# A change to a kernel

A Trainium2 kernel in raw Bass. Each change is traced through the code before it is run; then its result is given, and at the end why.

## The inputs

From the reference program:

~~~python
D_MODEL = 1024
BATCH = 1
SEQ = 256
DEPTH = 1
HEAD_DIM = 64
DILATED_GROUPS = ((128, 1), (512, 4), (2048, 16))
N_DIL = len(DILATED_GROUPS)
HEADS_PER_GROUP = 8
N_ATTN_HEADS = N_DIL * HEADS_PER_GROUP
ATTN_WIDTH = N_ATTN_HEADS * HEAD_DIM
ATTN_OUT_WIDTH = HEADS_PER_GROUP * HEAD_DIM
ATTN_BLOCK = 128
N_REL_BUCKETS = 32
REL_MAX_DISTANCE = 2048
D_INNER = 2 * D_MODEL
SSM_HEAD_DIM = 64
N_SSM_HEADS = D_INNER // SSM_HEAD_DIM
N_SSM_GROUPS = 4
HEADS_PER_SSM_GROUP = N_SSM_HEADS // N_SSM_GROUPS
D_STATE = 128
CONV_WIDTH = 4
SSD_CHUNK = 128
XBC_WIDTH = D_INNER + 2 * N_SSM_GROUPS * D_STATE
N_BRANCHES = 2
D_FF = -(-8 * D_MODEL // (3 * 256)) * 256
IN_PROJ_WIDTH = 3 * ATTN_WIDTH + D_INNER + XBC_WIDTH + N_SSM_HEADS + N_BRANCHES * D_MODEL
EPS = 1e-6
DEPTH_2 = 4
GRID_W = 64
CTX_LEN = 256
N_MIXERS = 3
D_FF_2 = 4 * D_MODEL
GLA_HEADS = 4
GLA_KEY_DIM = D_MODEL // 2
GLA_VAL_DIM = D_MODEL
GLA_DK = GLA_KEY_DIM // GLA_HEADS
GLA_DV = GLA_VAL_DIM // GLA_HEADS
def setup_inputs(seed=0):
    out = dict(first_inputs(seed))
    for name, value in second_inputs(seed + 1).items():
        if name != "x":
            out[name + "_2"] = value
    return out
def setup_inputs(seed=0):
    import zlib
    import numpy as np
    out = dict(_drawn_inputs(seed))
    spreads = {}
    factors = {'norm1_w': 2.782,
     'conv_b': 3.427,
     'ssm_norm_w': 4.72,
     'norm2_w': 3.795,
     'g_norm_mix_2': 5.091,
     'g_norm_mlp_2': 3.401,
     'gla_b_g_2': 4.261,
     'gla_g_head_2': 8.0,
     'conv_b_pw1_2': 43.289,
     'conv_b_dw_2': 37.326,
     'conv_ln_g_2': 43.538,
     'conv_ln_b_2': 178.795,
     'conv_b_pw2_2': 64.0,
     'attn_g_q_2': 28.379,
     'attn_g_k_2': 25.991,
     'd_skip': 2.9}
    for name, (base, spread) in spreads.items():
        noise = np.random.default_rng([zlib.crc32(name.encode()), seed]).standard_normal(out[name].shape)
        drawn = base * np.exp(spread * noise) if base else spread * noise
        out[name] = __import__('jax').numpy.asarray(drawn.astype(out[name].dtype))
    for name, factor in factors.items():
        out[name] = (out[name] * factor).astype(out[name].dtype)
    return out
~~~

## The kernel

This version passes the check below. Parts that the changes do not touch are left out, as marked.

~~~python
from contextlib import ExitStack
import numpy as np
import concourse.bass as bass
from concourse import mybir
F32 = mybir.dt.float32
F32R = mybir.dt.float32r
ALU = mybir.AluOpType
ACT = mybir.ActivationFunctionType
AX = mybir.AxisListType
P = 128
D = 1024
KC = D // P
S = 256
# ... lines 14 to 21 left out
HD = 64
# ... lines 23 to 39 left out
GH = 4
DV = 256
GCH = 64
TAPS = 31
PADT = TAPS // 2
TAPS_BESIDE = 11
# ... lines 46 to 53 left out
VEC, NVEC = layout([
    ("norm1", KC), ("norm2", KC), ("final", KC), ("conv_w", 4 * XC), ("conv_b", XC), ("dskip", DI // P),
# ... lines 56 to 106 left out
class Role:
    def __init__(self, eng, sems):
        self.eng, self.sems, self.n = eng, sems, {}
    def value(self, key):
        return self.n.get(key, 0)
    def next(self, name, k=1, key=None):
        key = key or "w " + name
        self.n[key] = self.n.get(key, 0) + k
        return self.sems[name], self.value(key)
    def made(self, name, k=1):
        self.n["m " + name] = self.n.get("m " + name, 0) + k
        return self.sems[name], k
    def answered(self, made, taken):
        return self.sems[taken], self.value("m " + made)
    def own(self, name):
        return self.sems[name], self.value("m " + name)
SEMS = (["raw_loaded%d" % i for i in range(RAW)] + [
    "params_loaded", "x_loaded", "rel_table", "rel_stored", "rel_loaded0", "rel_loaded1", "wg2_loaded",
# ... lines 125 to 131 stand in the diff
    "toend_in", "toend_exp", "toend_ready", "state_ready", "state_taken", "cb_ready", "cb_taken",
    "spread_ready", "gap_ready", "decay_ready", "spread_exp", "mix_ready", "y_ready", "y_taken",
    "zg_ready", "z_ready", "zlog_ready", "cum_ready", "expb_ready", "gaps_ready", "kd_exp", "kd_ready",
    "kdt_ready", "kdt_taken", "att_ready", "att_taken", "s_ready", "s_taken", "o_ready", "o_taken", "osq_ready",
    "ot_ready", "ot_taken", "tap_product", "tap_summed", "dw_partial", "dw_ready", "mean_summed", "mean_ready", "mean_taken", "centred", "ln_ready",
    "diag_ready", "head_squares", "heads_summed", "qstat_read", "qn_ready", "rot_ready", "rot_taken"])
def unit_plan():
    u = []
    def run(what, n):
        u.extend((what, k) for k in range(n))
# ... lines 142 to 145 left out
    run("xbc", 12)
# ... lines 147 to 154 left out
    for i in range(LAYERS):
# ... lines 156 to 161 left out
        elif i % 3 == 1:
# ... lines 163 to 188 left out
def mod_beside(what, k):
    if what in ("q", "k", "v"):
        return 0, ("q", "k", "v").index(what) * 6 + k
    if what == "xbc" and k < 6:
# ... lines 193 to 212 left out
def place(nc, ctx):
    b = Buffers()
    def sb(stack, name, shape, dt=F32):
        return stack.enter_context(nc.sbuf_tensor(name, shape, dt))
    b.vec = sb(ctx, "vec", [P, NVEC])
# ... lines 218 to 228 left out
    b.sg = [sb(ctx, f"sg{i}", [P, T2]) for i in range(2)]
    b.small = sb(ctx, "small", [P, 64])
    with ExitStack() as one:
        b.xn1 = [sb(one, f"xn1{n}", [P, KC, S], F32R) for n in ("hi", "lo")]
        b.attn_out = sb(one, "attn_branch_out", [P, KC, S])
        with ExitStack() as st:
            b.ao = [sb(st, f"ao{n}", [P, 4, S], F32R) for n in ("hi", "lo")]
            b.qk = sb(st, "qk", [P, 2 * AW // P, S])
            b.v = sb(st, "v", [P, 2, AW])
            b.rel = sb(st, "rel", [BUCKETS, 384 * (1 + NG)])
            b.relb = sb(st, "relb", [BUCKETS, NG * GROUP_HEADS])
            b.reltab = sb(st, "reltab", [GROUP_HEADS, NG, 384])
            b.bias = [sb(st, f"bias{i}", [P, NG, S]) for i in range(2)]
            b.logits = [sb(st, f"logits{i}", [P, NG, S]) for i in range(2)]
            b.turned = [sb(st, f"turned{i}", [P, 6, P]) for i in range(2)]
        b.y = sb(one, "y", [P, DI // P, S])
# ... lines 245 to 252 stand in the diff
            b.state1 = sb(st, "state1", [P, SSM_G, 512])
            b.bt = sb(st, "bt", [P, SSM_G, P])
            b.cbm = sb(st, "cbm", [P, SSM_G, P])
            b.gap = [sb(st, f"gap{i}", [P, 4, P]) for i in range(2)]
        with ExitStack() as st:
            b.big = [sb(st, f"big{n}", [P, DI // P, S], F32R) for n in ("hi", "lo")]
            b.ssm_out = sb(st, "ssm_branch_out", [P, KC, S])
    b.xn = [sb(ctx, f"xn{n}", [P, KC, T2], F32R) for n in ("hi", "lo")]
    with ExitStack() as st:
        b.hid = [sb(st, f"hid{n}", [P, KC, T2], F32R) for n in ("hi", "lo")]
    with ExitStack() as st:
# ... lines 264 to 273 left out
        b.gs2 = [[b.sg[i][:, j * DV:(j + 1) * DV] for j in range(2)] for i in range(2)]
    with ExitStack() as st:
# ... lines 276 to 278 left out
        b.tap = [sb(st, f"tap{i}", [P, T2]) for i in range(4)]
# ... lines 280 to 300 left out
def loads(nc, b, dram, R, sp):
    sp.dma_start(b.vec[:], dram["vec"]).then_inc(R.sems["params_loaded"], 16)
# ... lines 303 to 320 left out
def products(nc, b, R, pe, ring):
# ... lines 322 to 332 left out
    def unit(x, t, kc=KC, k0=0, tokens_out=False, fresh=False, single=False):
        s = g["unit"] % SPL
        pe.wait_ge(*R.next("lo_ready"))
        for c in range(1 if single else 2):
# ... lines 337 to 353 left out
            last.then_inc(*R.made("chunk_ready", both))
            g["chunks"] += both
        g["unit"] += 1
    def slow_unit(x, t):
        s = g["unit"] % SPL
        pe.wait_ge(*R.next("lo_ready"))
        for c in range(2):
            R.next("chunk_taken")
            pe.wait_ge(R.sems["chunk_taken"], g["chunks"] - 1)
            for k in range(KC):
                last = three(bank[2 + c][:, 0:t], [w[s][:, k, c * P:(c + 1) * P] for w in (b.whi, b.wlo)],
                             [h[:, k, 0:t] for h in x], k == 0, k == KC - 1)
                if k == KC - 1:
                    last.then_inc(*R.made("chunk_ready"))
# ... lines 368 to 415 left out
    last.then_inc(*R.made("rel_rows"))
    norm_sum(S)
    stage(6, b.xn1, S, fresh=True)
    stage(6, b.xn1, S)
    stage(6, b.xn1, S, tokens_out=True)
    pe.wait_ge(R.sems["chunk_taken"], 2 * at["attn_branch"])
# ... lines 422 to 435 left out
    before = R.n["w part_lo"]
# ... lines 437 to 464 left out
    stage(4, b.ao, S, kc=4, fresh=True)
    stage(12, b.xn1, S)
    stage(1, b.xn1, S, tokens_out=True)
    for ct in range(2):
        for gr in range(SSM_G):
            if gr == 0 and ct == 0:
                pe.wait_ge(R.sems["chunk_taken"], 2 * at["z"])
            if ct * SSM_G + gr >= 2:
                pe.wait_ge(*R.next("xs_taken"))
            for c in range(4):
                last = nc.tensor.transpose(bank[4 + gr % 2][:, c * P:(c + 1) * P],
                                           b.xbc[:, gr * 4 + c, ct * P:(ct + 1) * P], ident)
# ... lines 477 to 482 left out
    for gr in range(SSM_G):
        last = nc.tensor.transpose(bank[7][:, gr * P:(gr + 1) * P], b.xbc[:, 16 + gr, 0:P], ident)
# ... lines 485 to 493 left out
    def spread_sums(n):
# ... lines 495 to 497 left out
        elif n >= 10:
# ... lines 499 to 504 left out
    for ct in range(2):
        if ct:
            pe.wait_ge(*R.next("cb_taken"))
        for gr in range(SSM_G):
            last = mm(bank[4][:, gr * P:(gr + 1) * P], b.xbc[:, 16 + gr, ct * P:(ct + 1) * P],
                      b.xbc[:, 20 + gr, ct * P:(ct + 1) * P], start=True, stop=True)
# ... lines 511 to 531 left out
        norm_sum(S, n=4)
    stage(4, b.big, S, fresh=True)
    stage(4, b.big, S, k0=KC, fresh=True)
    stage(8, b.xn1, S)
    stage(4, b.big, S, fresh=True)
    norm_sum(S)
    for p, n in enumerate((8, 8, 6)):
        stage(n, b.xn1, S, fresh=(p == 0))
        stage(4, b.big, S, kc=n, fresh=True)
# ... lines 541 to 577 left out
        pe.wait_ge(R.sems["chunk_taken"], 2 * at[("gla_qk", i // 3)])
# ... lines 579 to 582 left out
        pe.wait_ge(R.sems["chunk_taken"], 2 * at[("gla_r", i // 3)])
# ... lines 584 to 641 left out
        pe.wait_ge(R.sems["chunk_taken"], 2 * at[("gla_out", i // 3)])
# ... lines 643 to 649 left out
    def attention():
# ... lines 651 to 707 left out
        pe.wait_ge(R.sems["chunk_taken"], 2 * at["att_out"])
# ... lines 709 to 715 left out
        turned_before, parts_before = R.value("w turned_taken"), R.value("w part_lo")
# ... lines 717 to 735 left out
    for i in range(LAYERS):
# ... lines 737 to 740 left out
        elif i % 3 == 1:
# ... lines 742 to 748 left out
def splits_and_functions(nc, b, R, act, ring):
    fn = nc.scalar.activation
# ... lines 751 to 755 left out
    def split():
# ... lines 757 to 759 left out
        if u >= SPL:
            act.wait_ge(*R.next("chunk_ready", 2, "hl_free"))
        nc.scalar.copy(b.whi[u % SPL][:], b.raw[pos % RAW][:]).then_inc(*R.made("hi_ready"))
        g["unit"] += 1
    def part(dst, src=None, width=None, by_chunk=None):
# ... lines 765 to 767 left out
            act.wait_ge(R.sems["chunk_taken"], by_chunk)
        src = b.part[g["part"] % 4][:, 0:width] if src is None else src
        nc.scalar.copy(dst, src).then_inc(*R.made("part_hi"))
        g["part"] += 1
    def chunk():
        act.wait_ge(*R.next("chunk_ready", 1, "evac"))
    def room():
        act.wait_ge(R.sems["chunk_taken"], R.value("evac") + (-2))
# ... lines 776 to 784 left out
    def bank_of(c):
        return bank[2 * (g["taken"] % SPL) + c]
    def square(c, src, t):
        if c == 2 or c >= 4:
            act.wait_ge(*R.next("square_summed"))
        fn(b.part[c % 2][:, 0:t], src, ACT.Square).then_inc(*R.made("square_ready"))
    def squares(src, t, n=KC):
        act.wait_ge(*R.next("norm_input"))
        act.wait_ge(R.sems["part_lo"], R.value("m part_hi"))
        for c in range(n):
            square(c, src(c), t)
    def taken_squares(t):
        def body(k):
            for c in range(2):
                R.n["evac"] += 1
                act.wait_ge(R.sems["chunk_taken"], R.value("evac"))
                square(2 * k + c, b.x[:, 2 * k + c, 0:t], t)
        return body
    def rstd(t, width):
# ... lines 804 to 806 left out
        fn(b.rstd[:, 0:t], bank[4][:, 0:t], ACT.Ln, bias=b.small[:, 63:64], scale=1.0 / width) \
            .then_inc(*R.made("stat_read"))
        act.wait_ge(*R.own("stat_read"))
        fn(b.rstd[:, 0:t], b.rstd[:, 0:t], ACT.Exp, scale=-0.5).then_inc(*R.made("rstd_ready"))
# ... lines 811 to 814 left out
    act.wait_ge(R.sems["dve_step"], 1)
    cv = VEC["c"][0]
    fn(b.small[:, 0:16], b.vec[:, cv:cv + 16], ACT.Sigmoid).then_inc(*R.made("gate_ready"))
# ... lines 818 to 823 left out
    def exponent(n):
        act.wait_ge(*R.next("neg_max"))
        nk = P * (n % 2 + 1)
        fn(b.logits[n % 2][:, :, 0:nk], b.logits[n % 2][:, :, 0:nk], ACT.Exp, bias=b.small[:, 20 + n % 2:21 + n % 2],
           accum_out=b.small[:, 24 + n % 2:25 + n % 2]).then_inc(*R.made("exp_ready"))
    for n in range(2 * GROUP_HEADS):
        exponent(n)
        act.wait_ge(*R.next("recip_ready"))
        nk = P * (n % 2 + 1)
        fn(b.logits[n % 2][:, :, 0:nk], b.logits[n % 2][:, :, 0:nk], ACT.Copy,
           scale=b.small[:, 28 + n % 2:29 + n % 2]).then_inc(*R.made("probs_ready"))
        if n % 4 == 1 and n > 1:
            part(b.ao[0][:, n // 4 - 1, :], width=S)
# ... lines 837 to 849 stand in the diff
    fn(b.dt[:, 7, 0, :], b.vec[:, al:al + SSM_HEADS], ACT.Exp).then_inc(*R.made("act_step"))
    ab = b.dt[:, 1, :, :]
    fn(ab, ab, ACT.Exp, scale=-1.0).then_inc(*R.made("act_step"))
    act.wait_ge(*R.own("act_step"))
    fn(ab, ab, ACT.Ln, bias=1.0).then_inc(*R.made("dt_log"))
    act.wait_ge(*R.next("toend_in"))
    fn(b.dt[:, 6, 0, :], b.dt[:, 6, 0, :], ACT.Exp).then_inc(*R.made("toend_exp"))
    for n in range(16):
        act.wait_ge(*R.next("gap_ready"))
        fn(b.gap[n % 2][:], b.gap[n % 2][:], ACT.Exp).then_inc(*R.made("decay_ready"))
        if n >= 8:
            fn(b.part[n % 2][:], bank[5 + n % 2][:], ACT.Exp).then_inc(*R.made("spread_exp"))
    def gates(k):
        for c in range(2):
            chunk()
            room()
            fn(b.sg[c][:, 0:S], bank_of(c)[:, 0:S], ACT.Sigmoid).then_inc(*R.made("gate_ready"))
# ... lines 867 to 883 left out
    for n in (8, 8, 6):
        def ffn(k):
            chunk()
            room()
            fn(b.sg[0][:, 0:S], bank_of(0)[:, 0:S], ACT.Sigmoid).then_inc(*R.made("gate_ready"))
            R.n["evac"] += 1
            part(b.big[0][:, k, :], width=S, by_chunk=R.value("evac"))
# ... lines 891 to 896 left out
    def wide_gates(t):
        def body(k):
            for c in range(2):
                chunk()
                room()
                fn(b.sg[c][:, 0:t], bank_of(c)[:, 0:t], ACT.Sigmoid).then_inc(*R.made("gate_ready"))
        return body
    def gla(i, t):
        last_layer = i == LAYERS - 1
        def log_gate(h, d):
            z, ab, eb, enb, cum = decay_buffers(b, h, d)
            act.wait_ge(*R.next("z_ready"))
            fn(ab, z, ACT.Abs).then_inc(*R.made("act_step"))
            act.wait_ge(*R.own("act_step"))
            fn(ab, ab, ACT.Exp, scale=-1.0).then_inc(*R.made("act_step"))
            act.wait_ge(*R.own("act_step"))
            fn(ab, ab, ACT.Ln, bias=1.0).then_inc(*R.made("zlog_ready"))
        def decays(h, d):
            z, ab, eb, enb, cum = decay_buffers(b, h, d)
            act.wait_ge(*R.next("cum_ready"))
            fn(eb, cum, ACT.Exp, scale=1.0 / 16).then_inc(*R.made("expb_ready"))
            fn(enb, cum, ACT.Exp, scale=-1.0 / 16).then_inc(*R.made("expb_ready"))
            act.wait_ge(*R.next("gaps_ready"))
            fn(z, z, ACT.Exp, scale=1.0 / 16).then_inc(*R.made("kd_exp"))
        def turned(h, d):
            act.wait_ge(*R.next("kdt_ready"))
            nc.scalar.copy(turned_keys(b, h, d), bank[5][:].rearrange("p (a t) -> p a t", t=P)) \
                .then_inc(*R.made("kdt_taken"))
        def output_norm(h, half):
            act.wait_ge(*R.next("o_ready"))
            at = 4 * h + 2 * half
            for tt in range(2):
                fn(b.modrow[:], bank[6 + half][:, tt * DV:(tt + 1) * DV], ACT.Square,
                   accum_out=b.small[:, at + tt:at + tt + 1]).then_inc(*R.made("act_step"))
                act.wait_ge(*R.own("act_step"))
            fn(b.small[:, 16 + at:18 + at], b.small[:, at:at + 2], ACT.Ln, bias=b.small[:, 63:64], scale=1.0 / DV) \
                .then_inc(*R.made("act_step"))
            act.wait_ge(*R.own("act_step"))
            fn(b.small[:, 32 + at:34 + at], b.small[:, 16 + at:18 + at], ACT.Exp, scale=-0.5) \
                .then_inc(*R.made("osq_ready"))
        def output_gate(k, c):
            chunk()
            fn(b.silu[:, 2 * k + c, 0:t], bank[2 + c][:, 0:t], ACT.Sigmoid).then_inc(*R.made("gate_ready"))
        def gated_parts(c, n, waits):
            for fc in range(c, c + n):
                act.wait_ge(*R.next("ot_taken", waits if fc == c else 1))
                nc.scalar.copy(b.xn[0][:, fc, 0:t], b.silu[:, fc, 0:t]).then_inc(*R.made("part_hi"))
# ... lines 944 to 987 left out
    def conv():
        def glu(k):
# ... lines 990 to 992 left out
            bg = VEC["pw1_b"][0] + KC + k
            fn(b.sg[0][:], bank_of(1)[:], ACT.Sigmoid, bias=b.vec[:, bg:bg + 1]).then_inc(*R.made("gate_ready"))
            act.wait_ge(R.sems["chunk_taken"], R.value("evac") - 1)
            for j in range(TAPS_BESIDE):
                tap = TAPS - TAPS_BESIDE + j
                if j != 5 and (j >= 4 or k):
                    act.wait_ge(*R.next("tap_summed"))
                w = VEC["dw_w"][0] + k * TAPS + tap
                fn(b.tap[(k * TAPS_BESIDE + j) % 4][:].rearrange("p (s t) -> p s t", s=2),
                   b.u[:, k, :, tap:tap + S], ACT.Copy, scale=b.vec[:, w:w + 1]).then_inc(*R.made("tap_product"))
        stage(8, glu)
        act.wait_ge(*R.next("mean_ready"))
        fn(b.nmean[:], bank[5][:], ACT.Copy, scale=1.0 / D).then_inc(*R.made("mean_taken"))
        squares(lambda c: b.dw[:, c, :], T2)
        rstd(T2, D)
        for c in range(KC):
            act.wait_ge(*R.next("ln_ready"))
            fn(b.sg[c % 2][:], b.dw[:, c, :], ACT.Sigmoid).then_inc(*R.made("gate_ready"))
            part(b.xn[0][:, c, :], width=T2)
        stage(4, taken_squares(T2))
    def attention():
        def head_rstd(u):
            for n, c in enumerate(HEADS_OF_BLOCK[u]):
# ... lines 1016 to 1018 left out
                fn(b.sg[n][:], bank[4 + n][:], ACT.Ln, bias=b.small[:, 63:64], scale=1.0 / HD) \
                    .then_inc(*R.made("qstat_read"))
                act.wait_ge(*R.own("qstat_read"))
                fn(b.sg[n][:], b.sg[n][:], ACT.Exp, scale=-0.5).then_inc(*R.made("rstd_ready"))
        def head_squares(u):
            if u:
                head_rstd(u - 1)
            for n, c in enumerate(HEADS_OF_BLOCK[u]):
                R.n["evac"] += 1
                act.wait_ge(R.sems["chunk_taken"], R.value("evac"))
                fn(b.part[n][:], b.aqk[:, c, :], ACT.Square).then_inc(*R.made("head_squares"))
            if not HEADS_OF_BLOCK[u]:
                R.n["evac"] += 2
        def exponent(n):
            nk = T2 if PAIR_STEPS[n][1] < 2 else S
            act.wait_ge(*R.next("neg_max"))
            for odd in range(2):
                col = 2 * (n % 2) + odd
                fn(b.prob[n % 2][odd][:, 0:nk], bank[SCORE_BANKS[n % 2][odd]][:, 0:nk], ACT.Exp,
                   bias=b.small[:, 20 + col:21 + col], scale=HD ** -0.5,
                   accum_out=b.small[:, 24 + col:25 + col]).then_inc(*R.made("exp_ready"))
        def diagonal(n):
            act.wait_ge(*R.next("recip_ready"))
            o = CST["ident"][0]
            for odd in range(2):
                col = 28 + 2 * (n % 2) + odd
                fn(b.diag[n % 2][odd][:], b.cst[:, o:o + P], ACT.Copy, scale=b.small[:, col:col + 1]) \
# ... lines 1046 to 1058 left out
    for i in range(LAYERS):
# ... lines 1060 to 1067 left out
        elif i % 3 == 1:
# ... lines 1069 to 1073 left out
        def hidden(k):
            for c in range(2):
                chunk()
                room()
                fn(b.sg[c][:, 0:t], bank_of(c)[:, 0:t], ACT.Relu).then_inc(*R.made("gate_ready"))
            for c in range(2):
                n = R.value("evac") + (c - 1)
# ... lines 1081 to 1084 left out
def halves_and_mixes(nc, b, R, pool, ring, dram):
# ... lines 1086 to 1093 left out
    def sum_squares(t, n=KC):
        total = b.part[2][:, 0:t]
        for c in range(1, n):
            pool.wait_ge(*R.next("square_ready", 2 if c == 1 else 1))
            if c > 1:
                pool.wait_ge(*R.own("square_summed"))
            tt(total, b.part[c % 2][:, 0:t], b.part[0][:, 0:t] if c == 1 else total, ALU.add) \
# ... lines 1101 to 1110 left out
    for h in range(GROUP_HEADS):
# ... lines 1112 to 1114 left out
        pool.dma_start(b.bias[h % 2][:], window).then_inc(R.sems[f"rel_loaded{h % 2}"], 16)
# ... lines 1116 to 1119 left out
    for n in range(16):
# ... lines 1121 to 1123 left out
        if ct:
            pool.wait_ge(*R.next("spread_exp"))
            last = tt(b.part[2 + n % 2][:].rearrange("p (h t) -> p h t", h=4),
                      b.part[n % 2][:].rearrange("p (h t) -> p h t", h=4),
                      b.xbc[:, 20 + gr:21 + gr, P:2 * P].to_broadcast([P, 4, P]), ALU.mult)
# ... lines 1129 to 1139 left out
    for i in range(LAYERS):
# ... lines 1141 to 1144 left out
            pool.wait_ge(R.sems["chunk_taken"], 2 * at[("gla_g1", i // 3)])
# ... lines 1146 to 1148 left out
        elif i % 3 == 1:
            for k in range(KC):
                for j in range(1, TAPS_BESIDE):
                    n = k * TAPS_BESIDE + j
                    pool.wait_ge(*R.next("tap_product", 2 if j == 1 else 1))
                    if j > 1:
                        pool.wait_ge(*R.own("tap_summed"))
                    elif k:
                        pool.wait_ge(*R.own("dw_ready"))
                    tt(b.taps[:], b.tap[n % 4][:], b.tap[(n - 1) % 4][:] if j == 1 else b.taps[:], ALU.add) \
                        .then_inc(*R.made("tap_summed"))
                pool.wait_ge(*R.next("dw_partial"))
                pool.wait_ge(*R.own("tap_summed"))
                tt(b.dw[:, k, :], b.dw[:, k, :], b.taps[:], ALU.add).then_inc(*R.made("dw_ready"))
                if k:
                    pool.wait_ge(*R.own("dw_ready"))
                    if k > 1:
                        pool.wait_ge(*R.own("mean_summed"))
                    tt(b.nmean[:], b.dw[:, k, :], b.dw[:, 0, :] if k == 1 else b.nmean[:], ALU.add) \
# ... lines 1168 to 1171 left out
            pool.wait_ge(R.sems["chunk_taken"], 2 * at["att_k"] + 2)
# ... lines 1173 to 1178 left out
def vectors(nc, b, R, dve, ring):
    ttn, sct, stt, cp = nc.vector.tensor_tensor, nc.vector.tensor_scalar, nc.vector.scalar_tensor_tensor, \
# ... lines 1181 to 1184 left out
    def vec(name, c=0, w=1):
        o = VEC[name][0]
        if isinstance(c, int):
            return b.vec[:, o + c:o + c + w]
        return b.vec[:, bass.ds(c + o, w)]
    def cst(name):
        return b.cst[:, CST[name][0]:CST[name][0] + CST[name][1]]
    def at_chunk(buf, c):
        if isinstance(c, int):
            return buf[:, c, :]
        return buf[:, bass.ds(c, 1), :].rearrange("p a t -> p (a t)")
    def step(ins):
        ins.then_inc(*R.made("dve_step"))
        dve.wait_ge(*R.own("dve_step"))
    def split():
        u = g["unit"]
        dve.wait_ge(*R.next("hi_ready"))
        ttn(b.wlo[u % SPL][:], b.raw[blocks[u] % RAW][:], b.whi[u % SPL][:], ALU.subtract).then_inc(*R.made("lo_ready"))
# ... lines 1203 to 1211 left out
    def chunk():
        dve.wait_ge(*R.next("chunk_ready"))
    def bank_of(c):
        return bank[2 * (g["taken"] % SPL) + c]
# ... lines 1216 to 1235 left out
    def take_mods(layer, k, n, sums):
        dve.wait_ge(R.sems["mod_ready"], MODU * layer + k + n)
        m = b.mod[layer % 2][:].rearrange("p (m s) -> p m s", s=2)
        ttn(m[:, 2 * k:2 * (k + n), :], sums[:, UC + 4 * k:UC + 4 * (k + n)].rearrange("p (m s) -> p m s", s=2),
            vec("b_mod", layer * MODC + 2 * k, 2 * n).unsqueeze(2).to_broadcast([P, 2 * n, 2]), ALU.add) \
            .then_inc(*R.made("mod_taken"))
        if k + n == MODU:
            dve.wait_ge(*R.own("mod_taken"))
            for which, name in enumerate(("g_mix", "g_mlp")):
                sc = m[:, (1 + 3 * which) * KC:(2 + 3 * which) * KC, :]
                stt(b.modg[layer % 2][:].rearrange("p (n c s) -> p n c s", n=2, s=2)[:, which, :, :], sc, 1.0,
                    vec(name, layer * KC, KC).unsqueeze(2).to_broadcast([P, KC, 2]), ALU.add, ALU.mult) \
                    .then_inc(*R.made("dve_step"))
            dve.wait_ge(*R.own("dve_step"))
    def take_to(buf, t, off=0, reverse=False, scale=None):
        def body(k):
            for c in range(2):
                chunk()
                dst, src = at_chunk(buf, k * 2 + (off + c)), bank_of(c)[:, 0:t]
# ... lines 1255 to 1257 left out
                if scale is None:
                    cp(dst, src).then_inc(*R.made("chunk_taken"))
                else:
                    sct(dst, src, scale, None, ALU.mult).then_inc(*R.made("chunk_taken"))
# ... lines 1262 to 1264 left out
    def settle():
        step(cp(b.small[:, 61:62], b.small[:, 63:64]))
    def norm1(name, dst=None):
# ... lines 1268 to 1270 left out
        for c in range(KC):
            if dst is None:
                stt(part(S), b.x[:, c, 0:S], vec(name, c), b.rstd[:, 0:S], ALU.mult, ALU.mult) \
                    .then_inc(*R.made("part_ready"))
            else:
                stt(dst[:, c, 0:S], b.x[:, c, 0:S], vec(name, c), b.rstd[:, 0:S], ALU.mult, ALU.mult) \
                    .then_inc(*R.made("dve_step"))
    step(nc.vector.memset(b.small[:], EPS))
    dve.wait_ge(R.sems["params_loaded"], 64)
    dve.wait_ge(*R.next("gate_ready"))
    step(nc.vector.memset(b.cond[:], 0.0))
    ttn(b.cond[:, :, 0:2], vec("c", 0, 16).rearrange("p (k s) -> p k s", s=2),
        b.small[:, 0:16].rearrange("p (k s) -> p k s", s=2), ALU.mult).then_inc(*R.made("cond_ready"))
    split()
    dve.wait_ge(*R.next("rel_rows"))
    for gr in range(NG):
        last = ttn(b.reltab[:, gr, :], bank[5 + gr][0:GROUP_HEADS, 0:384],
                   b.rel[0:GROUP_HEADS, 384 * (gr + 1):384 * (gr + 2)], ALU.add)
# ... lines 1289 to 1291 left out
    stage(6, take_to(b.qk, S, reverse=True))
    stage(6, take_to(b.qk, S, off=12))
    def take_v(k):
        for c in range(2):
            chunk()
            dst = b.v[:, c, k * UC:(k + 1) * UC] if isinstance(k, int) else b.v[:, c, bass.ds(k * UC, UC)]
            cp(dst, bank_of(c)[:, 0:UC]).then_inc(*R.made("chunk_taken"))
    stage(6, take_v)
    def front(n):
# ... lines 1301 to 1307 left out
        if qt == 0:
            stt(L[:, :, 0:nk], bank[4][:, 0:NG * P].rearrange("p (g k) -> p g k", g=NG), HD ** -0.5,
                b.bias[h % 2][:, :, o:o + nk], ALU.mult, ALU.add).then_inc(*R.made("logits_taken"))
        else:
            stt(L[:, 0:2, :], bank[6][:].rearrange("p (g k) -> p g k", g=2), HD ** -0.5,
                b.bias[h % 2][:, 0:2, o:o + nk], ALU.mult, ALU.add).then_inc(*R.made("dve_step"))
            stt(L[:, 2, :], bank[7][:, 0:nk], HD ** -0.5, b.bias[h % 2][:, 2, o:o + nk],
                ALU.mult, ALU.add).then_inc(*R.made("logits_taken"))
            dve.wait_ge(*R.own("dve_step"))
        dve.wait_ge(*R.own("logits_taken"))
        step(nc.vector.tensor_reduce(b.small[:, 16 + n % 2:17 + n % 2], L[:, :, 0:nk], AX.XY, ALU.max))
        sct(b.small[:, 20 + n % 2:21 + n % 2], b.small[:, 16 + n % 2:17 + n % 2], -1.0, None, ALU.mult) \
# ... lines 1320 to 1325 left out
    for n in range(16):
# ... lines 1327 to 1329 left out
            .then_inc(*R.made("recip_ready"))
        if n < 15:
            front(n + 1)
        dve.wait_ge(*R.next("turned_ready"))
        n0 = min(4, NG * kt)
        turned = b.turned[n % 2]
        last = cp(turned[:, 0:n0, :], bank[0][:, 0:n0 * P].rearrange("p (a t) -> p a t", t=P))
        if kt == 2:
            last = cp(turned[:, 4:6, :], bank[1][:, 0:2 * P].rearrange("p (a t) -> p a t", t=P))
        last.then_inc(*R.made("turned_taken"))
        if n % 4 == 0 and n:
# ... lines 1341 to 1369 stand in the diff
            ttn(b.dt[:, 0, c, :], bank_of(c)[:, 0:SSM_HEADS], vec("dt_b", 0, SSM_HEADS), ALU.add) \
                .then_inc(*R.made("chunk_taken"))
    stage(1, take_dt)
    dve.wait_ge(*R.own("chunk_taken"))
    lin, ab = b.dt[:, 0, :, :], b.dt[:, 1, :, :]
    stt(ab, lin, -1.0, lin, ALU.mult, ALU.max).then_inc(*R.made("dt_abs"))
    dve.wait_ge(*R.next("dt_log"))
    step(stt(b.dt[:, 3, :, :], lin, 0.0, ab, ALU.max, ALU.add))
    for ct in range(2):
        last = stt(b.dt[:, 2, ct, :], b.dt[:, 3, ct, :], -1.0, b.dt[:, 7, 0, :], ALU.mult, ALU.mult)
    last.then_inc(*R.made("dta_ready"))
    for ct in range(2):
        for gr in range(SSM_G):
            dve.wait_ge(*R.next("xs_turned"))
            ttn(b.xdt[:, ct, gr * 512:(gr + 1) * 512].rearrange("p (h d) -> p h d", d=HD),
# ... lines 1385 to 1388 left out
    for s in range(2):
        last = cp(b.dt[:, 4 + s, :, :], bank[6][:, 0:128].rearrange("p (c s h) -> p s c h", c=2, s=2)[:, s, :, :])
        step(last)
    ttn(b.dt[:, 6, 0, :], b.dt[:, 5, 0, :], b.dt[:, 4, 0, :], ALU.subtract).then_inc(*R.made("toend_in"))
# ... lines 1393 to 1395 left out
    dve.wait_ge(*R.own("xs_taken"))
    for gr in range(SSM_G):
        ttn(b.toend_x[:].rearrange("p (h d) -> p h d", d=HD),
# ... lines 1399 to 1403 left out
    def cb():
        dve.wait_ge(*R.next("cb_ready"))
        ttn(b.cbm[:], bank[4][:].rearrange("p (g t) -> p g t", g=4),
            cst("tri").unsqueeze(1).to_broadcast([P, 4, P]), ALU.mult).then_inc(*R.made("cb_taken"))
    def gap(n):
        ct, quad = n // 8, n % 8
        dve.wait_ge(*R.next("spread_ready"))
        for h in range(4):
            head = quad * 4 + h
            last = sct(b.gap[n % 2][:, h, :], bank[5 + n % 2][:, h * P:(h + 1) * P], b.dt[:, 4, ct, head:head + 1],
# ... lines 1414 to 1417 left out
    for n in range(16):
# ... lines 1419 to 1422 left out
        for c in range(2):
            ch = quad * 2 + c
            last = stt(b.y[:, ch, ct * P:(ct + 1) * P], b.xbc[:, ch, ct * P:(ct + 1) * P], vec("dskip", ch),
                       bank[n % 2][:, c * P:(c + 1) * P], ALU.mult, ALU.add)
# ... lines 1427 to 1430 left out
    dve.wait_ge(*R.own("y_taken"))
    def take_z(k):
        for c in range(2):
            chunk()
            dve.wait_ge(*R.next("gate_ready"))
            y = at_chunk(b.y, k * 2 + c)
            step(ttn(y, y, b.sg[c][:, 0:S], ALU.mult))
            ttn(y, bank_of(c)[:, 0:S], y, ALU.mult).then_inc(*R.made("chunk_taken"))
    stage(8, take_z)
    for gr in range(SSM_G):
        x_ready()
        dve.wait_ge(*R.next("rstd_ready"))
        for c in range(4):
            ch = 4 * gr + c
            stt(part(S), b.y[:, ch, :], vec("ssm_norm", ch), b.rstd[:, 0:S], ALU.mult, ALU.mult) \
                .then_inc(*R.made("part_ready"))
    def take_ssm(k):
        for c in range(2):
            chunk()
            o = b.ssm_out[:, 2 * (k % 4) + c, :]
            if k < 4:
                cp(o, bank_of(c)[:, 0:S]).then_inc(*R.made("chunk_taken"))
            else:
                ttn(o, bank_of(c)[:, 0:S], o, ALU.add).then_inc(*R.made("chunk_taken"))
    stage(8, take_ssm)
    dve.wait_ge(*R.own("chunk_taken"))
    def take_gates(k):
        for c in range(2):
            R.n["w chunk_ready"] += 1
            dve.wait_ge(*R.next("gate_ready"))
            ch = 2 * (k % 4) + c
            o = b.attn_out[:, ch, :] if k < 4 else b.ssm_out[:, ch, :]
            ttn(o, o, b.sg[c][:, 0:S], ALU.mult).then_inc(*R.made("chunk_taken"))
            if k >= 4:
                dve.wait_ge(*R.own("chunk_taken"))
                ttn(part(S), o, b.attn_out[:, ch, :], ALU.add).then_inc(*R.made("part_ready"))
    stage(8, take_gates)
    def add_to_x(k):
        for c in range(2):
            chunk()
            o = b.x[:, 2 * k + c, 0:S]
            ttn(o, bank_of(c)[:, 0:S], o, ALU.add).then_inc(*R.made("chunk_taken"))
    stage(4, add_to_x)
    norm1("norm2")
    for n in (8, 8, 6):
        def ffn(k):
            chunk()
            dve.wait_ge(*R.next("gate_ready"))
            ttn(b.sg[1][:, 0:S], bank_of(0)[:, 0:S], b.sg[0][:, 0:S], ALU.mult).then_inc(*R.made("chunk_taken"))
            dve.wait_ge(*R.own("chunk_taken"))
            p = part(S)
            chunk()
            ttn(p, bank_of(1)[:, 0:S], b.sg[1][:, 0:S], ALU.mult).then_inc(*R.made("chunk_taken"))
# ... lines 1484 to 1492 left out
    def norm_mod(i, which, t):
# ... lines 1494 to 1499 left out
        for c in range(KC):
# ... lines 1501 to 1505 left out
            step(ttn(p, b.x[:, c, 0:t], b.rstd[:, 0:t], ALU.mult))
            for s, o in streams(t):
                gcol = 2 * (which * KC + c) + s
                last = sct(p[:, o:o + S], p[:, o:o + S], b.modg[i % 2][:, gcol:gcol + 1],
                           mcol(i, 3 * which, c, s), ALU.mult, ALU.add)
            last.then_inc(*R.made("part_ready"))
    def add_gated(i, v, t):
        def body(k):
            for c in range(2):
                chunk()
                for s, o in streams(t):
                    ch = 2 * k + c
                    last = stt(b.x[:, ch, o:o + S], bank_of(c)[:, o:o + S], mcol(i, v, ch, s),
                               b.x[:, ch, o:o + S], ALU.mult, ALU.add)
                last.then_inc(*R.made("chunk_taken"))
        return body
    def gla(i, t):
        last_layer = i == LAYERS - 1
        gi = i // 3
        def g1take(k):
            dve.wait_ge(*R.next("chunk_ready", 2))
            cp(b.g1[:], bank_of(0)[0:48, :]).then_inc(*R.made("chunk_taken", 2))
        def log_gate(h, d):
            z, ab, eb, enb, cum = decay_buffers(b, h, d)
            dve.wait_ge(*R.next("zg_ready"))
            sct(z, bank[4][:], vec("gla_b", (gi * 2 + d) * GH + h), None, ALU.add).then_inc(*R.made("z_ready"))
        def sum_gates(h, d):
            z, ab, eb, enb, cum = decay_buffers(b, h, d)
            dve.wait_ge(*R.next("zlog_ready"))
            step(stt(z, z, 0.0, ab, ALU.min, ALU.subtract))
            way = lambda a: a if d == 0 else a[:, ::-1]
            nc.vector.tensor_tensor_scan(way(cum), cst("restart"), way(z), 0.0, ALU.mult, ALU.add) \
                .then_inc(*R.made("cum_ready"))
            dve.wait_ge(*R.own("cum_ready"))
            c3 = cum.rearrange("p (n t) -> p n t", t=GCH)
            ttn(z.rearrange("p (n t) -> p n t", t=GCH), c3[:, :, END[d]:END[d] + 1].to_broadcast([P, 8, GCH]),
                c3, ALU.subtract).then_inc(*R.made("gaps_ready"))
        def decay(h, d):
# ... lines 1544 to 1546 left out
            ttn(gated_queries(b, h, d), q, eb, ALU.mult).then_inc(*R.made("dve_step"))
            cp(b.ends[h % 2][d][:].unsqueeze(2),
               eb.rearrange("p (n t) -> p n t", t=GCH)[:, :, END[d]:END[d] + 1]).then_inc(*R.made("dve_step"))
            dve.wait_ge(*R.next("expb_ready"))
            ttn(kb, k, kb, ALU.mult).then_inc(*R.made("dve_step"))
            dve.wait_ge(*R.next("kd_exp"))
            ttn(kd, k, z, ALU.mult).then_inc(*R.made("kd_ready"))
        def take_weights(h, d):
            dve.wait_ge(*R.next("att_ready"))
            ttn(b.att[h % 2][d][:, :, :], bank[4][:, 0:4 * GCH].rearrange("p (a t) -> p a t", t=GCH),
                cst("causal" if d == 0 else "anticausal").unsqueeze(1).to_broadcast([P, 4, GCH]), ALU.mult) \
                .then_inc(*R.made("att_taken"))
        def update(h, s, d):
# ... lines 1560 to 1564 left out
            else:
                dve.wait_ge(R.sems["s_taken"], R.n["m s_taken"] - 1)
                stt(new, old, b.ends[h % 2][d][:, n:n + 1], bank[d][:, 0:DV], ALU.mult, ALU.add) \
                    .then_inc(*R.made("s_taken"))
        gh = VEC["g_head"][0] + gi * DV
        def scale_output(h, half):
            dve.wait_ge(*R.next("osq_ready"))
            for tt in (2 * half, 2 * half + 1):
                col = 32 + 4 * h + tt
                last = stt(b.go[:, tt, :], bank[6 + half][:, (tt % 2) * DV:(tt % 2 + 1) * DV],
                           b.small[:, col:col + 1], b.vec[:, gh:gh + DV], ALU.mult, ALU.mult)
            last.then_inc(*R.made("o_taken"))
        def gate_output(h, c, o, n, turn_bank):
            dve.wait_ge(*R.next("ot_ready"))
            dve.wait_ge(*R.own("chunk_taken"))
            r = b.silu[:, 2 * h + c, o:o + n]
            ttn(r, turn_bank[:, o:o + n], r, ALU.mult).then_inc(*R.made("ot_taken"))
            if o == 0:
                in_place()
        def take_gate(k, c):
            chunk()
            dve.wait_ge(*R.next("gate_ready"))
            r = b.silu[:, 2 * k + c, 0:t]
            ttn(r, bank[2 + c][:, 0:t], r, ALU.mult).then_inc(*R.made("chunk_taken"))
        END = (GCH - 1, 0)
        def qk(k):
            for c in range(2):
                chunk()
                ch = 2 * k + c
                scale = (D // 2 // GH) ** -0.5 if k < 2 else 1.0
                sct(b.gqk[:, ch, :], bank_of(c)[:], scale, None, ALU.mult).then_inc(*R.made("chunk_taken"))
# ... lines 1596 to 1599 left out
        def vtake(k):
            for c in range(2):
                chunk()
                cp(b.gv[:, 2 * c:2 * c + 2, k * UC:(k + 1) * UC], bank_of(c)[:].rearrange("p (a n) -> p a n", a=2)) \
                    .then_inc(*R.made("chunk_taken"))
            if k == 0:
                dve.wait_ge(*R.own("chunk_taken"))
                decay(0, 0)
                decay(0, 1)
            elif k < 3:
# ... lines 1610 to 1616 left out
        for h in range(GH):
            ahead = h + 1 < GH
            for s in range(8):
# ... lines 1620 to 1627 left out
                elif s == 1:
# ... lines 1629 to 1632 left out
                elif s == 2:
# ... lines 1634 to 1637 left out
                elif s == 3:
# ... lines 1639 to 1641 left out
                elif s == 4:
# ... lines 1643 to 1646 left out
                elif s == 5:
                    if ahead:
                        sum_gates(h + 1, 1)
                    elif not last_layer:
                        gate_output(h, 0, S, S, bank[5])
                elif s == 6:
                    if ahead:
                        decay(h + 1, 1)
                    elif not last_layer:
                        gate_output(h, 1, S, S, bank[4])
                elif ahead:
# ... lines 1658 to 1665 left out
    def conv(i):
        for c in range(KC):
            for o in (0, PADT + S):
                nc.vector.memset(b.u[:, c, :, o:o + PADT], 0.0).then_inc(*R.made("dve_step"))
        dve.wait_ge(*R.own("dve_step"))
        def glu(k):
            chunk()
            dve.wait_ge(*R.next("gate_ready"))
            u = b.u[:, k, :, PADT:PADT + S]
            stt(u, bank_of(0)[:].rearrange("p (s t) -> p s t", s=2), vec("pw1_b", k),
                b.sg[0][:].rearrange("p (s t) -> p s t", s=2), ALU.add, ALU.mult).then_inc(*R.made("chunk_taken"))
            chunk()
            dve.wait_ge(*R.own("chunk_taken"))
            acc = b.dw[:, k, :].rearrange("p (s t) -> p s t", s=2)
            w = lambda tap: vec("dw_w", k * TAPS + tap)
            sct(acc, b.u[:, k, :, 0:S], w(0), vec("dw_b", k), ALU.mult, ALU.add).then_inc(*R.made("chunk_taken"))
            dve.wait_ge(*R.own("chunk_taken"))
            for tap in range(1, TAPS - TAPS_BESIDE):
                ins = stt(acc, b.u[:, k, :, tap:tap + S], w(tap), acc, ALU.mult, ALU.add)
                if tap < TAPS - TAPS_BESIDE - 1:
                    step(ins)
                else:
                    ins.then_inc(*R.made("dw_partial"))
        stage(8, glu)
        dve.wait_ge(*R.next("mean_taken"))
        for c in range(KC):
            ttn(b.dw[:, c, :], b.dw[:, c, :], b.nmean[:], ALU.subtract).then_inc(*R.made("dve_step"))
        x_ready()
        dve.wait_ge(*R.next("rstd_ready"))
        for c in range(KC):
            step(ttn(b.dw[:, c, :], b.dw[:, c, :], b.rstd[:], ALU.mult))
# ... lines 1697 to 1701 left out
        def take(k):
            for c in range(2):
                chunk()
                ch = 2 * k + c
# ... lines 1706 to 1711 left out
    def silu(c):
        dve.wait_ge(*R.next("gate_ready"))
        ttn(part(T2), b.dw[:, c, :], b.sg[c % 2][:], ALU.mult).then_inc(*R.made("part_ready"))
    def attention(i):
# ... lines 1716 to 1721 left out
        def take_rotated(u):
            for n, c in enumerate(HEADS_OF_BLOCK[u]):
                dve.wait_ge(*R.next("rot_ready"))
                ttn(b.part[2][:, 0:S], bank[6 + n][:, 0:S], sin, ALU.mult).then_inc(*R.made("dve_step"))
                step(ttn(b.part[2][:, S:T2], b.aqk[:, c, 0:S], cos, ALU.mult))
                ttn(b.aqk[:, c, 0:S], b.part[2][:, 0:S], b.part[2][:, S:T2], ALU.add).then_inc(*R.made("rot_taken"))
                dve.wait_ge(*R.own("rot_taken"))
        def take_heads(u):
            for n, ch in enumerate(HEADS_OF_BLOCK[u]):
                chunk()
                cp(b.aqk[:, ch, :], bank_of(n)[:]).then_inc(*R.made("chunk_taken"))
# ... lines 1733 to 1741 left out
            if u >= 1:
                dve.wait_ge(*R.own("chunk_taken"))
                scale_heads(u - 1)
        def maxima(n):
# ... lines 1746 to 1748 left out
            for odd in range(2):
                nc.vector.tensor_reduce(b.small[:, 16 + col + odd:17 + col + odd],
                                        bank[SCORE_BANKS[n % 2][odd]][:, 0:nk], AX.X, ALU.max) \
                    .then_inc(*R.made("dve_step"))
            dve.wait_ge(*R.own("dve_step"))
# ... lines 1754 to 1790 left out
    for i in range(LAYERS):
# ... lines 1792 to 1800 left out
        def hidden(k):
            for c in range(2):
                chunk()
                dve.wait_ge(*R.next("gate_ready"))
# ... lines 1805 to 1817 left out
        sems = {n: ctx.enter_context(nc.semaphore(n)) for n in SEMS}
# ... lines 1819 to 1834 left out
def lay_out(a):
# ... lines 1836 to 1844 left out
        "conv_w": taps(a["conv_w"][0]), "conv_b": feat(a["conv_b"]),
# ... lines 1846 to 1854 left out
    vec = np.concatenate([cols[n] for n in VEC], axis=1)
# ... lines 1856 to 1954 left out
~~~

## The check

Each version is built for the chip and then run in the instruction-level simulator with its race detector on. The run must end, and the outputs must be finite and agree with the reference within bounds. A version can fail by a data race, a semaphore race, a deadlock, NaN or inf, wrong values, a read of memory that it has not written, or a refusal by the build. The simulator fills memory that was never written with NaN and refuses most reads of bytes that still belong to an earlier tile. The race detector takes semaphore waits and drains, with what follows from them, as order. Queue order serves between TensorE's matmuls and transposes, except in the row-tile case below; on another engine it does not order a compute instruction's write after an earlier compute instruction's read, whatever the distance. It also counts as data races, when nothing orders them, two engines on one PSUM bank and 32-partition quadrant, reads included; two matmuls from different row tiles of one tiling mode into one bank and quadrant; and two Pool instructions in which different Q7 cores both read or both write the same 16 partitions, the cores being counted from each operand's start partition. A wait on an engine's compute instruction covers its earlier compute instructions. Most reads of SBUF or PSUM bytes last written under another tensor's name are refused, padding included.

## Change 1, to the kernel above

~~~diff
--- before.py
+++ after.py
@@ -125,7 +125,7 @@
     "rope_loaded", "result_ready", "stored",
     "cond_ready", "mod_ready", "mod_taken", "mod_rows", "mod_rows_taken", "hi_ready", "lo_ready", "chunk_ready", "chunk_taken", "part_ready", "part_hi", "part_lo",
     "dve_step", "act_step", "norm_input", "square_ready", "square_summed", "sum_ready", "stat_read", "rstd_ready",
-    "gate_ready", "rel_rows", "cin_ready", "conv_ready",
+    "gate_ready", "rel_rows", "cin_ready", "conv_ready", "xbc_ready",
     "scores_ready", "logits_taken", "neg_max", "exp_ready", "recip_ready", "probs_ready", "turned_ready",
     "turned_taken", "values_ready",
     "dt_abs", "dt_log", "dta_ready", "sums_ready", "xs_turned", "xs_taken", "b_turned", "b_taken",
@@ -245,8 +245,8 @@
         with ExitStack() as st:
             b.xbc = sb(st, "xbc", [P, XC, S])
             with ExitStack() as cv:
-                b.cin = [sb(cv, f"cin{i}", [P, S + 4]) for i in range(2)]
-                b.cacc = [sb(cv, f"cacc{i}", [P, S]) for i in range(2)]
+                b.cin = [sb(cv, f"cin{i}", [P, S + 4]) for i in range(4)]
+                b.cacc = [sb(cv, f"cacc{i}", [P, S]) for i in range(4)]
             b.xdt = sb(st, "xdt", [P, 2, DI])
             b.dt = sb(st, "dt", [P, 8, 2, SSM_HEADS])
             b.toend_x = sb(st, "toend_x", [P, 512])
@@ -837,13 +837,24 @@
     part(b.ao[0][:, 3, :], width=S)
     stage(4)
     def conv_in(k):
+        if k >= 2:
+            act.wait_ge(*R.next("xbc_ready", 2))
         for c in range(2):
+            n, w, bias = 2 * (k % 2) + c, VEC["conv_w"][0] + 4 * (2 * k + c) + 3, VEC["conv_b"][0] + 2 * k + c
             chunk()
-            nc.scalar.copy(b.cin[c][:, 3:3 + S], bank_of(c)[:, 0:S]).then_inc(*R.made("cin_ready"))
+            nc.scalar.copy(b.cin[n][:, 3:3 + S], bank_of(c)[:, 0:S])
+            fn(b.cacc[n][:], bank_of(c)[:, 0:S], ACT.Identity, scale=b.vec[:, w:w + 1], bias=b.vec[:, bias:bias + 1]) \
+                .then_inc(*R.made("cin_ready"))
+        if k:
+            conv_gates(k - 1)
+    def conv_gates(k):
         for c in range(2):
             act.wait_ge(*R.next("conv_ready"))
-            fn(b.sg[c][:, 0:S], b.cacc[c][:], ACT.Sigmoid).then_inc(*R.made("gate_ready"))
+            fn(b.sg[c][:, (k % 2) * S:(k % 2 + 1) * S], b.cacc[2 * (k % 2) + c][:], ACT.Sigmoid) \
+                .then_inc(*R.made("gate_ready"))
     stage(12, conv_in)
+    conv_gates(11)
+    R.next("xbc_ready", 4)
     stage(1)
     al = VEC["a_log"][0]
     act.wait_ge(*R.next("dt_abs"))
@@ -1341,29 +1352,31 @@
             pair(n // 4 - 1)
     pair(3)
     stage(4, take_to(b.attn_out, S))
-    for c in range(2):
+    for c in range(4):
         step(nc.vector.memset(b.cin[c][:, 0:3], 0.0))
     def conv4(k):
-        for c in range(2):
-            dve.wait_ge(*R.next("cin_ready"))
-            R.n["w chunk_ready"] += 1
-            ch = k * 2 + c
-            if c == 0:
-                dve.wait_ge(*R.own("dve_step"))
-            sct(b.cacc[c][:], b.cin[c][:, 0:S], vec("conv_w", ch * 4), vec("conv_b", ch), ALU.mult, ALU.add) \
-                .then_inc(*R.made("chunk_taken"))
-            dve.wait_ge(*R.own("chunk_taken"))
-            for tap in (1, 2, 3):
-                ins = stt(b.cacc[c][:], b.cin[c][:, tap:tap + S], vec("conv_w", ch * 4 + tap), b.cacc[c][:],
+        for tap in range(3):
+            for c in range(2):
+                n, ch = 2 * (k % 2) + c, 2 * k + c
+                if tap == 0:
+                    dve.wait_ge(*R.next("cin_ready"))
+                    R.n["w chunk_ready"] += 1
+                elif tap == 1:
+                    dve.wait_ge(R.sems["chunk_taken"], R.value("m chunk_taken") + (c - 1))
+                else:
+                    dve.wait_ge(R.sems["dve_step"], R.value("m dve_step") - 1)
+                ins = stt(b.cacc[n][:], b.cin[n][:, tap:tap + S], vec("conv_w", ch * 4 + tap), b.cacc[n][:],
                           ALU.mult, ALU.add)
-                if tap < 3:
-                    step(ins)
-                else:
-                    ins.then_inc(*R.made("conv_ready"))
+                ins.then_inc(*R.made(("chunk_taken", "dve_step", "conv_ready")[tap]))
+        if k:
+            conv_out(k - 1)
+    def conv_out(k):
         for c in range(2):
             dve.wait_ge(*R.next("gate_ready"))
-            ttn(at_chunk(b.xbc, k * 2 + c), b.cacc[c][:], b.sg[c][:, 0:S], ALU.mult).then_inc(*R.made("dve_step"))
+            ttn(at_chunk(b.xbc, k * 2 + c), b.cacc[2 * (k % 2) + c][:], b.sg[c][:, (k % 2) * S:(k % 2 + 1) * S],
+                ALU.mult).then_inc(*R.made("xbc_ready"))
     stage(12, conv4)
+    conv_out(11)
     def take_dt(k):
         for c in range(2):
             chunk()
~~~

### Trace

1. The hunks in order.
   - SEMS gains `xbc_ready`.
   - `place`: `cin` and `cacc` go from 2 to 4 buffers each.
   - ScalarE `conv_in`/`conv_gates`: adds a wait on `xbc_ready`, slots `n = 2*(k%2)+c`, an Identity activation that writes tap 3 plus bias into `cacc[n]`, sigmoids one unit late into halves of `sg[c]`, a tail `conv_gates(11)` and a count of 4.
   - VectorE: memsets four `cin` heads. `conv4` runs taps 0 to 2 with the two chunks interleaved, on `chunk_taken`, `dve_step` and `conv_ready`. `conv_out` is delayed by one unit and increments `xbc_ready`.

2. Space and names. Growth is 2·(1040+1024) = 4128 B inside the `cv` stack, which closes before `xdt`. The four pairs take 8256 B and `xdt` alone takes 2·2048·4 = 16384 B at the same start, so the peak of that stack does not rise. `sg` is `[P, T2]`; with T2 holding two streams of S = 256, the halves 0:256 and 256:512 fit.

3. First writers. `cin[n]` columns 0:3 come from `for c in range(4): step(nc.vector.memset(b.cin[c][:, 0:3], 0.0))`, and columns 3:259 from the ScalarE copy. Tap 2 reads 2:258, which is inside. `cacc[n]` is written whole by the Identity activation before tap 0 reads it. Its scale and bias are `[P,1]` columns of `b.vec`, which the Trainium skill allows for an ACTIVATE (ScalarE page), and a PSUM source with an SBUF destination is legal there.

4. Does the copy into `cin` without an increment leave tap 0 unguarded? The copy stands in front of the activation that carries `cin_ready`. A wait on an engine's compute instruction covers its earlier compute instructions, and tap 0 does `dve.wait_ge(*R.next("cin_ready"))`. Both `cin[n]` and `cacc[n]` are covered. The same wait shows both PSUM reads finished before tap 0 increments `chunk_taken`, so TensorE gets the bank back only after them.

5. Values. `w` has offset `4*(2k+c)+3`, the old tap 3 weight, and multiplies the unshifted chunk, which is what `cin[:, 3:3+S]` held. The bias is added once. Taps 0 to 2 use `ch*4+tap`. The sum is the old one in another order.

6. Reuse of slots, and deadlock. Unit k=2 on ScalarE waits `xbc_ready >= 2`, which `conv_out(0)` supplies at the end of `conv4(1)`. That needs `cin_ready` of unit 1 and the gates of unit 0, both issued in `conv_in(1)`: no cycle. At k=7 the wait is 12, meaning `conv_out(0..5)` done, so unit 5 has released slots 2, 3. Its taps come before that `conv_out`, so the reads of `cin[2]`, `cin[3]` are past too. At k=11 the wait is 20, meaning units 0 to 9. `conv_gates(k-1)` then overwrites the `sg` half last read by `conv_out(k-3)`, covered by the same wait. The tail `conv_gates(11)` overwrites the half read by `conv_out(9)`, covered by 20. Ten waits of 2 plus the bookkeeping `R.next("xbc_ready", 4)` make 24, the number that VectorE increments.

7. Do later readers of `b.xbc` lose an order? The TensorE transposes first wait `chunk_taken` up to `2 * at["z"]`, which includes the increments in `take_dt`. Those VectorE instructions follow `conv_out(11)`, so the wait covers it. The later overwrite of the `cv` bytes by `xdt` follows `xs_turned`, after those transposes. That closes.

8. The VectorE waits inside `conv4`, for k = 0. Let C and E be the counts of `m chunk_taken` and `m dve_step` before the unit.
   - Tap 0, c=0: increments `chunk_taken` to C+1. Tap 0, c=1: to C+2.
   - Tap 1, c=0: the wait is `R.value("m chunk_taken") + (c - 1)` = C+1, its own tap 0. It increments `dve_step` to E+1.
   - Tap 1, c=1: the count is still C+2, so the wait is C+2, its own tap 0. It increments `dve_step` to E+2.
   - Tap 2, c=0: the wait is `R.value("m dve_step") - 1` = E+1, its own tap 1. It increments `conv_ready`, not `dve_step`.
   - Tap 2, c=1: `m dve_step` is still E+2, so the wait is again E+1, the tap 1 of c=0.

9. Is tap 1 of c=1 ordered before tap 2 of c=1 by anything else? Both are `stt` on `b.cacc[1]`: one writes all 256 columns, the other reads and rewrites them in place. The first one's own increment is E+2, and between the two VectorE waits neither for it nor for the later increment of `conv_ready` by tap 2 of c=0. The wait at E+1 covers earlier instructions, and tap 1 of c=1 is a later one. Tap 2 of c=0 stands between them in the queue, but it touches `cacc[0]` and carries no wait on E+2. The Trainium skill (VectorE page) says that the pipeline DRAIN is not a visibility fence for a same-engine read after a write. It does report that one intervening op removed the stale read in its measurement, but the detector takes semaphore waits and drains as order, and neither is here. The in-place rewrite also follows tap 1's own read of `cacc[1]`, and queue order outside TensorE does not order a write after an earlier read.

10. Does the pattern recur, or might a neighbour hide it? For k=1 the slots are 2, 3 and the race falls on `cacc[3]`. A middle unit, k=6, has it on `cacc[1]` again, and k=11 on `cacc[3]`. `conv_out(k-1)` and its `gate_ready` wait come only after tap 2, too late to help. The counts are fixed by the code, so the missing order is there in every one of the 12 units.

11. Weighing. Space, slot reuse, first writes, arithmetic and the cross-engine handshakes close. The tap 2 wait for the second chunk is one short of its own producer, on every schedule. Stale values could follow on the chip, but the unordered pair of accesses to `cacc[1]` comes first, in unit 0. The forecast is a data race in SBUF on VectorE; the remaining doubt is whether the detector credits the instruction in between.

Verdict before the run: it fails with a data race (chance of passing: 8 in 100).

### Result

The version failed with a data race.

~~~text
RaceCondition: Single-core race (core 0)
READ(cacc1) without proper synchronization with prior op WRITE(cacc1) which is DVE instruction #209, but this READ is only synchronized with DVE instructions through #208.
Prior Instruction I-23928 : DVE TensorScalarPtr wait:S[chunk_taken]>=46 out=[dt.float32@cacc1_set:[[256, 128], [1, 256]]] in=[dt.float32@cin1_set+1:[[260, 128], [1, 256]], dt.float32@vec_set+29:[[1338, 128], [1, 1]], dt.float32@cacc1_set:[[256, 128], [1, 256]]] op0=AluOpType.mult reverse0=False op1=AluOpType.add reverse1=False apply_transpose=False is_tensor_scalar_addr=False is_scalar_tensor_tensor=True is_tensor_tensor_scan=False negate_second_output=False  update:S[dve_step]++1
Current Instruction I-23932 : DVE TensorScalarPtr wait:S[dve_step]>=31 out=[dt.float32@cacc1_set:[[256, 128], [1, 256]]] in=[dt.float32@cin1_set+2:[[260, 128], [1, 256]], dt.float32@vec_set+30:[[1338, 128], [1, 1]], dt.float32@cacc1_set:[[256, 128], [1, 256]]] op0=AluOpType.mult reverse0=False op1=AluOpType.add reverse1=False apply_transpose=False is_tensor_scalar_addr=False is_scalar_tensor_tensor=True is_tensor_tensor_scan=False negate_second_output=False  update:S[conv_ready]++1
  F
~~~

## Trying a fix

Steps 8 and 9 found this fault: the message's `S[dve_step]>=31` is E+1, the tap 1 of `cacc0`, while DVE #209 on `cacc1` raises the count to 32. The wait therefore covers only through #208; the second chunk of tap 2 must wait for E+2.

~~~diff
--- before.py
+++ after.py
@@ -1365,5 +1365,5 @@
                     dve.wait_ge(R.sems["chunk_taken"], R.value("m chunk_taken") + (c - 1))
                 else:
-                    dve.wait_ge(R.sems["dve_step"], R.value("m dve_step") - 1)
+                    dve.wait_ge(R.sems["dve_step"], R.value("m dve_step") + (c - 1))
                 ins = stt(b.cacc[n][:], b.cin[n][:, tap:tap + S], vec("conv_w", ch * 4 + tap), b.cacc[n][:],
                           ALU.mult, ALU.add)
~~~

With `(c - 1)` the two tap 2 waits are E+1 and E+2, each the tap 1 of its own `cacc` buffer. Both increments precede both waits in the queue, so no deadlock arises, and no count or space total changes. The interleaving stays. The remaining risk is a second fault hidden behind the first, such as an unordered reuse of the four slots or of the `sg` halves; the counts traced for `xbc_ready` speak against it. Chance of passing: 89 in 100.

The patched version passed the check.

The run confirms that the wait for each chunk's own tap 1 removes the race, and no second fault showed. The patch cures the fault with an order that the program lacked, and keeps the interleaved chunks, the four slots and the delayed `conv_out`. It gives up only the freedom of the second chunk's tap 2 to start before its own tap 1 is complete. The patched version was not run on a chip.

## Why change 1 failed

The rule comes from the check: a VectorE read of what an earlier VectorE instruction wrote, in place or not, needs a semaphore wait or a drain that reaches its producer. Before the change, `if tap < 3: step(ins)` waited for the own increment of taps 1 and 2, as the wait on `chunk_taken` did for tap 0.

Whether a chip would be harmed is unclear: one VectorE instruction intervenes here, and this pattern was not run on a chip.

The trace in hindsight. Steps 8 and 9 decided it, and both hold. Step 7 rested on the left-out definition of `at["z"]`. The result settles the doubt in step 11: the detector gives the intervening instruction no credit. The failing run stopped in the first unit, so it did not show the recurrence of step 10 by itself. The pass of the patched version supports the closings of steps 2 to 7 for the simulator only.

To carry over. When in-place VectorE chains are interleaved under one counter, work out each wait's value for every chain after the last increment, and check that it reaches that chain's own producer. Here the constant offset of -1 serves the first of two chains and falls one short for the second.
